# Two-layer conditioned transformer with pooling, latent attention, feed-forward and mixture of experts

A Trainium2 kernel in raw Bass, and a series of changes to it. Each change is traced through the code, then its result is given.

The kernel runs two conditioned layers over 384 tokens: a convolution and pooling mixer with a feed-forward block, then latent attention and a Fourier branch with a top-two mixture of experts. Each engine has its own program, and counting semaphores alone order them. Feed-forward and expert weights arrive by DMA in a ring of six pieces; the scalar engine's `high` rounds a piece, the vector engine's `low` stores the remainder, and the tensor engine multiplies both parts, with `hi_done`, `lo_done` and `w_used` counting pieces copied, split and released. Modulation panels 0 to 15 pass through `ada` on the tensor and vector engines, using PSUM banks 6 and 7. The expert part walks items of up to 128 tokens listed in `TAB`: one-hot matmuls gather tokens, seven units of 256 hidden columns are processed, and each item's result is scattered back into `YACC` during the next item, the last one's after the loop.

## The inputs

The reference program's inputs, by name, type and shape:

~~~text
x_prompt: float32 [1, 128, 1024]
x_sample: float32 [1, 256, 1024]
cache_ckv: float32 [1, 1, 128, 256]
cache_kpe: float32 [1, 1, 128, 64]
c: float32 [1, 1024]
c_ctx: float32 [1024]
ada_w: float32 [2, 1024, 6144]
ada_b: float32 [2, 6144]
ln_g: float32 [2, 2, 1024]
ln_b: float32 [2, 2, 1024]
ev_w_in: float32 [1, 1024, 2048]
ev_conv_w: float32 [1, 3, 512]
ev_pool_w: float32 [1, 4, 128, 128]
ev_pool_scale: float32 [1, 512]
ev_w_out: float32 [1, 1024, 1024]
ffn_w_gate: float32 [1, 1024, 2816]
ffn_w_up: float32 [1, 1024, 2816]
ffn_w_down: float32 [1, 2816, 1024]
od_w_in: float32 [1, 1024, 960]
od_q_norm: float32 [1, 384]
od_kv_norm: float32 [1, 256]
od_w_q_b: float32 [1, 384, 1536]
od_w_kv_b: float32 [1, 256, 2048]
od_fnet_w: float32 [1, 256, 256]
od_w_out: float32 [1, 1280, 1024]
moe_router: float32 [1, 1024, 8]
moe_w_gate: float32 [1, 8, 1024, 1792]
moe_w_up: float32 [1, 8, 1024, 1792]
moe_w_down: float32 [1, 8, 1792, 1024]
~~~

## The kernel

This version passes the check below. Parts that the changes do not touch are left out, as marked.

~~~python
from contextlib import ExitStack
import numpy as np
import concourse.bass as bass
from concourse import mybir
F32 = mybir.dt.float32
F32R = mybir.dt.float32r
I32 = mybir.dt.int32
ALU = mybir.AluOpType
ACT = mybir.ActivationFunctionType
AX = mybir.AxisListType
P = 128
D = 1024
KD = D // P
SEQ, DEC, PAST = 128, 256, 128
TOK = SEQ + DEC
NG = TOK // P
DEPTH = 2
CONV = 512
NPOOL = 4
WINDOWS = (2, 4, 8, 16)
FF = 2816
NF = FF // P
NH = 8
NOPE, ROPE, VD = 128, 64, 128
QR, KVR = 384, 256
FG, FGD = 4, 64
FD = FG * FGD
ODD_IN = QR + KVR + ROPE + FD
NE = 8
FFE = 1792
GRID_W = 64
ALPHA = float((2 * DEPTH) ** 0.25)
LN_EPS, RMS_EPS = 1e-5, 1e-6
SCALE = float((NOPE + ROPE) ** -0.5)
SLOT = 6144
PANEL = SLOT // KD
NPANEL = 6 * D // PANEL
UCOL = 256
UNITS_FF = FF // UCOL
UNITS_E = FFE // UCOL
CODES = 3 * NE
SCRATCH = 13600
TABLE = 16
# ... lines 44 to 49 left out
def base_constants():
    n = np.arange(P)
    row = lambda v: np.tile(np.asarray(v, np.float32)[None, :], (P, 1))
    cand = [(e, r) for e in range(NE) for r in (1, 2)]
    return columns([
# ... lines 55 to 58 left out
        ("expert", row(np.tile(np.arange(NE), NG))),
# ... lines 60 to 65 left out
def odd_constants():
# ... lines 67 to 81 left out
    return columns([
        ("cos", np.tile(np.cos(ang).T, (2, 1))),
        ("sin", np.tile(np.sin(ang).T, (2, 1))),
# ... lines 85 to 97 left out
BASE, BASE_ROWS = base_constants()
(ODD, ODD_ROWS), (DFT, DFT_ROWS) = odd_constants()
class Pieces:
    def __init__(self):
        self.n, self.landed = 0, [0] * RING
# ... lines 103 to 107 left out
    def skip(self, n, landed):
        self.n += n
        self.landed = [a + b for a, b in zip(self.landed, landed)]
class Ring:
    def __init__(self):
        self.landed, self.used, self.units = [0] * 4, [0] * 4, {}
# ... lines 114 to 119 left out
    def __init__(self, eng, sem):
        self.eng, self.sem, self.n = eng, sem, 0
# ... lines 122 to 140 left out
        r.unit(("pair", i), 3, PAIR_DMAS)
    for name, at in ((("odout", 0), 1), (("odout", 1), 2), (("ada", 15), 3), (("ada", 14), 1)):
        r.unit(name, at, 1)
    return r, before_ff, pair
NROWS = 35 + 2 * 4 * KD
EV_ORDER = (3, 0, 1, 2)
SOON = 4
RING = 6
PIECE = 1024
PAIR_DMAS = 3 + 3 + 2 + 2
def build(nc, x_prompt, x_sample, cache_ckv, cache_kpe, c, c_ctx, ada_w, ada_b, ln_g, ln_b, ev_w_in, ev_conv_w,
          ev_pool_w, ev_pool_scale, ev_w_out, ffn_w_gate, ffn_w_up, ffn_w_down, od_w_in, od_q_norm, od_kv_norm,
          od_w_q_b, od_w_kv_b, od_fnet_w, od_w_out, moe_router, moe_w_gate, moe_w_up, moe_w_down,
          base_rows, odd_rows, dft_rows, pool_inv, y_prompt, y_sample, new_ckv, new_kpe):
    ctx = ExitStack()
    with ctx:
        def sb(name, shape, dt=F32):
            return ctx.enter_context(nc.sbuf_tensor("sb_" + name, shape, dt))
        def sem(name):
            return ctx.enter_context(nc.semaphore(name))
        gate_rows = nc.dram_tensor("gate_rows", (DEPTH, 4, D), F32, kind="Internal").ap()
        WR = sb("ring", [P, 4, SLOT])
        ring_at = nc.sbuf_base - 4 * 4 * SLOT
        RAW = WR[:, 0, :].rearrange("p (r n) -> p r n", r=RING)
        WS = nc.alloc_sbuf_tensor_at("sb_split_weights", [P, RING, 2, PIECE], F32R, offset=ring_at + 4 * SLOT)
        AS = nc.alloc_sbuf_tensor_at("sb_split_acts", [P, SLOT], F32R, offset=ring_at + 12 * SLOT)
        X = sb("x", [P, NG, D])
        HT = sb("ht", [P, KD, TOK])
        GB = sb("gate_rows", [P, 2, D])
        LG = sb("ln_gain", [P, D])
        LB = sb("ln_bias", [P, D])
        T = sb("temp", [P, D])
        CST = sb("constants", [P, BASE_ROWS.shape[1]])
        MT = sb("mod_cols", [P, DEPTH, 6 * KD, 2])
        ROWS = sb("rows", [NROWS, P])
        BROWS = sb("mod_bias_rows", [DEPTH * 6 * KD, P])
        COLS = sb("cols", [P, NROWS])
        BCOLS = sb("mod_bias", [P, DEPTH * 6 * KD])
        SC = sb("silu_cond", [P, KD, 2])
        STG = sb("mod_stage", [2, 2, PANEL])
        GS = sb("gate_stage", [KD, 4, P])
        LT = T[0:NE, 0:TOK]
        ROUT = sb("router", [P, KD, NE])
        SM = sb("small", [P, 160])
        TAB = sb("item_table", [1, 1 + 2 * TABLE], I32)
        SCR = sb("scratch", [P, SCRATCH])
        scratch_at = nc.sbuf_base - 4 * SCRATCH
        PS = ctx.enter_context(nc.psum_tensor("ps", [P, 8, 512], F32))
        def cst(name, rows=P):
            at, n = BASE[name]
            return CST[0:rows, at:at + n]
# ... lines 192 to 199 left out
        ZW, UW = SEQ + DEC + 4, SEQ + DEC + 32
        UX, UB, Z, UP, ICNT, SA, SBB, CV, MIX, PW = carve(
            4 * TOK, 4 * TOK, 4 * ZW, 4 * UW, 4 * TOK, UW, UW, ZW, 8 * TOK, 4 * P)
        r4 = lambda a, n: a.rearrange("p (a n) -> p a n", a=n)
        UX, UB, Z, UP, ICNT, MIX, PW = (r4(a, n) for a, n in
                                            ((UX, 4), (UB, 4), (Z, 4), (UP, 4), (ICNT, 4), (MIX, 8), (PW, 4)))
        PP = MIX[:, 4:8, :]
        SEGZ = ((0, 1, SEQ), (SEQ, SEQ + 3, DEC))
        SEGU = ((0, 8, SEQ), (SEQ, SEQ + 24, DEC))
        SIL, HF = carve(TOK, TOK)
        HFS = nc.alloc_sbuf_tensor_at("sb_split_hidden", [P, 2, 2, TOK], F32R, offset=scratch_at + 4 * 1024)
        HX = AS[:, :].rearrange("p (s k n) -> p s k n", s=2, k=KD)
        (U, KDUP, CK, QHT, CKT, KPT, OC, FNW, GT, AT) = carve(
            NG * ODD_IN, 4 * P, KVR, 3 * TOK, 2 * 512, 512, ODD_ROWS.shape[1], 2 * FD, 2 * TOK, 4992)
        DC = AT[:, 2304:2304 + DFT_ROWS.shape[1]]
        KVN = AT[:, 3600:3600 + KVR]
        U, KDUP, QHT, CKT, FNW, GT = (r4(a, n) for a, n in ((U, NG), (KDUP, 4), (QHT, 3), (CKT, 2), (FNW, 2), (GT, 2)))
        FA = r4(AT[:, 0:2 * 768], 2)
        FT = r4(AT[:, 1536:1536 + 2 * TOK], 2)
        cut = np.cumsum([0, 2 * TOK, TOK, 256, 1024, 1024, 2 * TOK, 2 * TOK])
        QN, QP, RT, KT, VV, PB, PTB = (AT[:, int(a):int(b)] for a, b in zip(cut[:-1], cut[1:]))
        QN, KT, VV, PB, PTB = (r4(a, n) for a, n in ((QN, 2), (KT, 2), (VV, 4), (PB, 2), (PTB, 2)))
# ... lines 222 to 225 left out
        HK, YACC, PM, PG = (r4(a, n) for a, n in ((HK, NG), (YACC, NG), (PM, NG), (PG, NG)))
        XES = AS[:, 0:2 * D].rearrange("p (s n) -> p s n", s=2)
        EHS = AS[:, 2 * D:2 * D + 2 * UCOL].rearrange("p (s n) -> p s n", s=2)
        YS = AS[:, 2 * D + 2 * UCOL:4 * D + 2 * UCOL].rearrange("p (s n) -> p s n", s=2)
        PT = AS[:, 4 * D + 2 * UCOL:4 * D + 2 * UCOL + TOK]
# ... lines 231 to 253 left out
        FF_ITERS = (UNITS_FF - 1) // 2
        pieces = Pieces()
        FF_FIRST = [pieces.take(2) for _ in range(4)] + [pieces.take(1)]
        ff_n, ff_landed = pieces.n, list(pieces.landed)
        FF_UNIT_LANDED = [32 if (r - ff_n) % RING < 4 else 16 for r in range(RING)]
        pieces.skip(RING * (UNITS_FF - 1), [(UNITS_FF - 1) * v for v in FF_UNIT_LANDED])
        FF_LAST = pieces.take(1)
        E_FIRST = [pieces.take(2) for _ in range(4)]
        e_n, e_landed = pieces.n, list(pieces.landed)
        E_UNIT_LANDED = [32 if (r - e_n) % RING < 4 else 16 for r in range(RING)]
        def stream_piece(base_n, base_landed, per_unit, unit, c):
            at = (base_n + c) % RING
            return unit * RING + (base_n + c), at, unit * per_unit[at] + (base_landed[at] + per_unit[at])
# ... lines 267 to 269 left out
        FF_LAST_USED = RING * (UNITS_FF - 1) + 1
        e_used = lambda unit, c: unit * RING + (e_n - RING + c)
        GATES_AT = {7: (0, 1), 11: (2,), 15: (3,)}
        FOLDS_AT = {7: (1,), 11: (2,), 14: (3,)}
        MIXER_PANELS = -(-2 * D // PANEL)
        COMBOS = [(h, qt) for h in range(2) for qt in range(NG)]
        NC6 = len(COMBOS)
        def keys(qt):
            return (0, 1) if qt == 0 else (1, 4)
        def slot(name):
            return WR[:, ring.units[name][0], :]
        def wait_unit(eng, name):
            sl, land, _ = ring.units[name]
            eng.wait_ge(landed[sl], land)
        def more_items(eng):
            eng.wait_ge(tab_ready, 1)
            return eng.value_load(TAB[0:1, 0:1], min_val=NE - 1, max_val=TABLE - 4)
# ... lines 287 to 289 left out
        def _(sp):
# ... lines 291 to 294 left out
            def panel(dst, src, n, k, name):
                sp.dma_start(dst[:, 0:k * n].rearrange("p (k n) -> p k n", k=k),
                             src.rearrange("(k p) n -> p k n", p=P)).then_inc(landed[ring.units[name][0]], 16)
            def load(name, src):
                free(name)
                rows, n = src.shape
                panel(slot(name), src, n, rows // P, name)
            def raw_free(n, more=0):
                if isinstance(n, int) and n < RING:
                    return
                sp.wait_ge(lo_done, n - (RING - 1) + more)
            def gate_up_piece(piece, gate, up, more=0):
                n, at, _ = piece
                raw_free(n, more)
# ... lines 309 to 322 left out
            def ff_down(piece, u, b):
                down_piece(piece, fd[:, bass.ds(u, 1), b, :])
            def moe_gate_up(piece, e, u, c, more=0):
                one, rows, cols = bass.ds(e, 1), slice(2 * c * P, (2 * c + 2) * P), slice(u * UCOL, (u + 1) * UCOL)
                gate_up_piece(piece, moe_w_gate[0, one, rows, cols].rearrange("e (k p) n -> p (e k) n", p=P),
# ... lines 328 to 339 left out
            def ada(n):
                l, p = divmod(n, NPANEL)
                load(("ada", n), ada_w[l, :, p * PANEL:(p + 1) * PANEL])
# ... lines 343 to 484 left out
        def _(act):
# ... lines 486 to 499 left out
            def sqrt_ln(n):
                for g in range(NG):
                    sqrt_of(n + g, 2 * g, 1)
            def modulate(st):
                l, j = divmod(st, 2)
                act.wait_ge(mt_ready, st) if st else act.wait_ge(cols_done, MIXER_PANELS)
                for q in (0, 1, 2, 3, 5):
                    g, half = divmod(q, 2)
                    cond = min(g, 1)
                    act.wait_ge(xt_t, 2 * NG * st + q + 1)
                    for b in range(4):
                        k = half * 4 + b
                        last = nc.scalar.activation(HT[:, k, g * P:(g + 1) * P], PS[:, q, b * P:(b + 1) * P], ACT.Identity,
                                                    scale=MT[:, l, (3 * j + 1) * KD + k, cond:cond + 1],
                                                    bias=MT[:, l, 3 * j * KD + k, cond:cond + 1])
                    last.then_inc(ht_a, 1)
            modulate(0)
            for t in range(12):
                act.wait_ge(u_ps, t + 1)
                if t >= 4:
                    dst = (UX, UB)[t // 4 - 1]
                    nc.scalar.copy(dst[:, t % 4, :], PS[:, t % 4, 0:TOK]).then_inc(u_act, 1)
                else:
                    act.wait_ge(z_pad, 2)
# ... lines 524 to 532 left out
            def high(piece, used_up):
                n, at, land = piece
                act.wait_ge(raw_in[at], land)
                if used_up is not None:
                    act.wait_ge(w_used, used_up)
                nc.scalar.copy(WS[:, at, 0, :], RAW[:, at, :]).then_inc(hi_done, 1)
            def ff_hidden(f, b):
                act.wait_ge(g_ps, f + 1)
                nc.scalar.activation(SIL, PS[:, 6, 0:TOK], ACT.Silu).then_inc(sil, 1)
                act.wait_ge(ff_h, f + 1)
                nc.scalar.copy(HFS[:, b, 0, :], HF).then_inc(fh_hi, 1)
            act.wait_ge(ht_d, 2)
            act.wait_ge(ht_a, 10)
            for k in range(KD):
                if k == 0:
                    act.wait_ge(used[3], ring_before_ff[3])
                nc.scalar.copy(HX[:, 0, k, :], HT[:, k, :]).then_inc(hx_hi, 1)
            for at in (1, 2):
                act.wait_ge(used[at], ring_before_ff[at])
# ... lines 552 to 564 left out
            for q in range(2 * NG):
                h, g = divmod(q, NG)
                act.wait_ge(odi_ps, q + 1)
                nc.scalar.copy(U[:, g, h * 480:(h + 1) * 480], PS[:, q, 0:480]).then_inc(odu, 1)
            act.wait_ge(odu, 2 * NG)
            for g in range(NG):
# ... lines 571 to 589 left out
            with act.Fori(0, NH // 2) as i:
                for q in range(3):
                    act.wait_ge(pj_ps, i * 7 + q + 1)
                    nc.scalar.copy(QN[:, q, :] if q < 2 else QP, PS[:, q, 0:TOK]).then_inc(pj_a, 1)
                for cc in range(NC6 + 2):
                    if cc < NC6:
# ... lines 596 to 602 left out
                    if cc >= 2:
                        b = cc - 2
                        n = P * (keys(COMBOS[b][1])[1] - keys(COMBOS[b][1])[0])
                        act.wait_ge(pt_ps, i * NC6 + b + 1)
                        nc.scalar.copy(PTB[:, b % 2, 0:n], PS[:, 2 + b % 2, 0:n]).then_inc(pt_ready, 1)
            sqrt_ln(8)
            modulate(3)
            act.wait_ge(lgt_ps, 1)
            nc.scalar.copy(LT, PS[0:NE, 0, 0:TOK]).then_inc(lgt_sb, 1)
            act.wait_ge(kv_out, 32)
            for q in range(2 * NG):
                g, half = divmod(q, 2)
                act.wait_ge(hkt_ps, q + 1)
                nc.scalar.copy(HK[:, g, half * 512:(half + 1) * 512], PS[:, 1 + q, :]).then_inc(hk, 1)
            act.wait_ge(d_ready, 1)
            nc.scalar.activation(MS[:, 3:6], MS[:, 0:3], ACT.Exp).then_inc(ex_ready, 1)
            def dispatched(i):
                act.wait_ge(disp_ps, i + 1)
                nc.scalar.copy(XES[:, 0, :], PS[:, 4:6, :].rearrange("p a n -> p (a n)")).then_inc(xe_hi, 1)
            def y_out(i):
                act.wait_ge(yd, i)
                nc.scalar.copy(YS[:, 0, :], PS[:, 2:4, :].rearrange("p a n -> p (a n)")).then_inc(ysb, 1)
            def item(i, first):
                for u in range(UNITS_E):
                    v = i * UNITS_E + u
                    act.wait_ge(gu_ps, v + 1)
                    nc.scalar.activation(ESIL, PS[:, 0, 0:UCOL], ACT.Silu).then_inc(esil, 1)
                    if u == UNITS_E - 1:
                        dispatched(i + 1)
                    for c in range(SOON):
                        high(e_piece(v, c), e_used(v, c))
                    if u == 0 and not first:
                        y_out(i)
                    act.wait_ge(t_ps, v + 1)
                    nc.scalar.copy(EHS[:, 0, :], PS[:, 1, 0:UCOL]).then_inc(eht_hi, 1)
                    for c in range(SOON, RING):
                        high(e_piece(v, c), e_used(v, c))
            for at in (1, 2):
                act.wait_ge(used[at], ring.used[at])
            for c in range(4):
                high(E_FIRST[c], None)
            act.wait_ge(used[3], ring.used[3])
            dispatched(0)
            more = more_items(act)
            item(0, True)
            with act.Fori(0, more) as j:
                item(j + 1, False)
            y_out(more + 1)
            sqrt_ln(11)
        @block.vector
        def _(dve):
            ch = Chain(dve, dve_chain)
            V = nc.vector
            for ct in range(4):
                V.memset(Z[:, ct, :], 0.0)
                V.memset(UP[:, ct, :], 0.0).then_inc(z_pad, 1) if ct >= 2 else V.memset(UP[:, ct, :], 0.0)
            dve.wait_ge(z_pad, 2)
            dve.wait_ge(rows_t, 1)
# ... lines 661 to 666 left out
            ch(last)
            def ada(group, between={}):
                def cols(n):
                    l, p = divmod(n, NPANEL)
                    k = PANEL // P
                    at = l * 6 * KD + p * k
                    dve.wait_ge(cols_t, n + 1)
                    V.tensor_tensor(MT[:, l, p * k:(p + 1) * k, :], PS[:, 7, 384:384 + 2 * k].rearrange("p (k c) -> p k c", c=2),
                                    BCOLS[:, at:at + k].unsqueeze(2).broadcast_to([P, k, 2]), ALU.add).then_inc(cols_done, 1)
                for n in group:
                    if n > group[0]:
                        cols(n - 1)
                    dve.wait_ge(mm_a, n + 1)
                    if n >= 2:
                        dve.wait_ge(cols_t, n - 1)
                    V.tensor_copy(STG[:, n % 2, 0:384], PS[0:2, 6, 0:384]).then_inc(st_a, 1)
                    dve.wait_ge(mm_b, n + 1)
                    V.tensor_copy(STG[:, n % 2, 384:768], PS[0:2, 7, 0:384]).then_inc(st_b, 1)
                    if n in between:
                        between[n]()
                cols(group[-1])
                for n in GATES_AT.get(group[-1], ()):
                    a = slice(2 * (n % 2), 2 * (n % 2) + 2)
                    dve.wait_ge(gates_t, GATES_AT[group[-1]][-1] + 1)
                    if n >= 2:
                        dve.wait_ge(stored, 16 * (n - 1))
                    V.tensor_copy(GS[:, a, :], PS[0:KD, 6, 256 * (n % 2):256 * (n % 2) + 256].rearrange("k (a p) -> k a p", a=2))\
                        .then_inc(gates_out, 1)
                for st in FOLDS_AT.get(group[-1], ()):
                    l, j = divmod(st, 2)
                    dve.wait_ge(cols_done, group[-1] + 1)
                    lg, lb = (COLS[:, at + (st - 1) * KD:at + st * KD].unsqueeze(2).broadcast_to([P, KD, 2]) for at in (35, 67))
                    shift, scale = (MT[:, l, (3 * j + i) * KD:(3 * j + i + 1) * KD, :] for i in range(2))
                    tmp = T[:, 0:2 * KD].rearrange("p (k c) -> p k c", c=2)
                    ch(V.tensor_tensor(tmp, scale, lb, ALU.mult))
                    ch(V.tensor_tensor(shift, shift, tmp, ALU.add))
                    V.tensor_tensor(scale, scale, lg, ALU.mult).then_inc(mt_ready, 1)
# ... lines 704 to 711 left out
            def layer_norm(st, n_sd, y_of):
                dve.wait_ge(lnp_in, 48 * (st + 1))
                def residual(g):
                    x = X[:, g, :]
                    y = y_of(g)
                    if st:
                        dve.wait_ge(x_full, NG * (st - 1) + g + 1)
                    ch(V.tensor_tensor(T[:, :], y, GB[:, min(g, 1), :], ALU.mult))
                    ch(V.scalar_tensor_tensor(x, x, ALPHA, T[:, :], ALU.mult, ALU.add))
                    for b in range(2):
                        ch(V.bn_stats(SM[:, 16 + 6 * b:22 + 6 * b], X[:, g, b * 512:(b + 1) * 512]))
                    ch(V.bn_aggr(SM[:, 28 + 2 * g:30 + 2 * g], SM[:, 16:28]))
                    V.tensor_scalar(SM[:, 2 * g:2 * g + 1], SM[:, 29 + 2 * g:30 + 2 * g], LN_EPS, None, ALU.add).then_inc(var_ready, 1)
                def normalise(g):
                    x = X[:, g, :]
                    dve.wait_ge(var_ready, n_sd + g)
                    rsqrt(n_sd + g, 2 * g, 1)
                    V.tensor_scalar(x, x, SM[:, 28 + 2 * g:29 + 2 * g], SM[:, 2 * g + 1:2 * g + 2], ALU.subtract, ALU.mult)\
                        .then_inc(ln_x, 1)
                    if st == 2 * DEPTH - 1 and g:
                        dve.wait_ge(ln_x, NG * st + g + 1)
                        ch(V.tensor_tensor(x, x, LG[:, :], ALU.mult))
                        V.tensor_tensor(x, x, LB[:, :], ALU.add).then_inc(x_last, 1)
                residual(0)
                for g in range(1, NG):
                    residual(g)
                    normalise(g - 1)
                normalise(NG - 1)
            def y_psum(st):
                def y(g):
                    dve.wait_ge(y_ps, NG * st + g + 1)
                    return PS[:, 2 * g:2 * g + 2, :].rearrange("p a n -> p (a n)")
                return y
            def modulate(st):
                l, j = divmod(st, 2)
                dve.wait_ge(mt_ready, st) if st else dve.wait_ge(cols_done, MIXER_PANELS)
                dve.wait_ge(xt_t, 2 * NG * st + 5)
                for k in range(4):
                    last = V.tensor_scalar(HT[:, k, 2 * P:3 * P], PS[:, 4, k * P:(k + 1) * P],
                                           MT[:, l, (3 * j + 1) * KD + k, 1:2], MT[:, l, 3 * j * KD + k, 1:2],
                                           ALU.mult, ALU.add)
                last.then_inc(ht_d, 1)
# ... lines 754 to 777 left out
            ada(range(8, 12), {8: lambda: modulate(1), 10: split_h})
            def low(piece):
                n, at, _ = piece
                dve.wait_ge(hi_done, n + 1)
                V.tensor_tensor(WS[:, at, 1, :], RAW[:, at, :], WS[:, at, 0, :].bitcast(F32), ALU.subtract)\
                    .then_inc(lo_done, 1)
# ... lines 784 to 814 left out
            ch(V.tensor_scalar(SM[:, 67:70], SM[:, 43:46], 1.0 / KVR, RMS_EPS, ALU.mult, ALU.add))
            V.tensor_scalar(SM[:, 70:82], T[:, 101:101 + 72:6], LN_EPS, None, ALU.add).then_inc(var_ready, 1)
            dve.wait_ge(var_ready, 7)
            rsqrt(7, 64, 18)
# ... lines 819 to 842 left out
            for q in range(4):
                j, seg = divmod(q, 2)
                dve.wait_ge(f1_ps, q + 1)
                dst = FA[:, j, 0:256] if seg == 0 else FA[:, j, 256:768]
                V.tensor_copy(dst, PS[:, q, 0:256 if seg == 0 else 512]).then_inc(fa, 1)
            for j in range(2):
                dve.wait_ge(f2_ps, j + 1)
                V.tensor_copy(FT[:, j, :], PS[:, 4 + j, 0:TOK]).then_inc(ft, 1)
            for j in range(2):
                dve.wait_ge(f3_ps, j + 1)
                V.tensor_copy(GT[:, j, :], PS[:, j, 0:TOK]).then_inc(gt if j == 0 else o_ready, 1)
            per = 2 + NC6 * 2
            base = ch.n
            with dve.Fori(0, NH // 2) as i:
# ... lines 857 to 864 left out
                for cc in range(NC6 + 4):
                    if cc < NC6:
# ... lines 867 to 869 left out
                        ch(V.reduce_max(mx, PS[:, cc % 2, 0:n], AX.X))
                        V.tensor_scalar(nm, mx, -SCALE, None, ALU.mult).then_inc(nmax, 1)
                    if 1 <= cc <= NC6:
                        b = cc - 1
# ... lines 874 to 883 left out
                        V.tensor_copy(HT[:, bass.ds(i * 2 + h, 1), qt * P:(qt + 1) * P],
                                      PS[:, 4 + b % 2:5 + b % 2, 0:P]).then_inc(o_ready, 1)
            ch.n = base + per * (NH // 2)
            layer_norm(2, 8, y_psum(2))
            ada([14])
            modulate(3)
            ada([15])
            b3 = lambda a: a.unsqueeze(2).broadcast_to([P, NG, NE])
            cut = iter(range(8, 900, 24))
            take = lambda: MS[:, next(cut) + 4:][:, 0:24].rearrange("p (g e) -> p g e", g=NG)
            L, EQ, VI, K1, K2, L2, G, G2, M, PMX = (take() for _ in range(10))
            small = MS[:, 270:300]
            m1, m2, im, w1, w2 = (small[:, 3 * j:3 * j + 3] for j in range(5))
            eidx = cst("expert").rearrange("p (g e) -> p g e", g=NG)
            dve.wait_ge(lg_ps, 1)
            dve.wait_ge(kv_out, 32)
            ch(V.tensor_copy(L, PS[:, 0, TOK:TOK + 24].rearrange("p (g e) -> p g e", g=NG)))
            def best(src, m, k):
                ch(V.tensor_reduce(m, src, AX.X, ALU.max))
                ch(V.tensor_tensor(EQ, src, b3(m), ALU.is_equal))
                ch(V.scalar_tensor_tensor(VI, EQ, -100.0, eidx, ALU.mult, ALU.add))
                ch(V.tensor_reduce(im, VI, AX.X, ALU.min))
                ch(V.tensor_tensor(k, VI, b3(im), ALU.is_equal))
# ... lines 907 to 910 left out
            V.tensor_tensor(MS[:, 0:3], m2, m1, ALU.subtract).then_inc(d_ready, 1)
            V.memset(YACC.rearrange("p a n -> p (a n)"), 0.0).then_inc(cb_done, 1)
            dve.wait_ge(ex_ready, 1)
            ch(V.tensor_scalar(w1, MS[:, 3:6], 1.0, None, ALU.add))
            ch(V.reciprocal(w1, w1))
            ch(V.tensor_tensor(w2, MS[:, 3:6], w1, ALU.mult))
            ch(V.tensor_tensor(G, K1, b3(w1), ALU.mult))
            ch(V.tensor_tensor(G2, K2, b3(w2), ALU.mult))
            ch(V.tensor_tensor(G, G, G2, ALU.add))
            dve.wait_ge(m_ready, 1)
            dve.wait_ge(pos_ps, 1)
            ch(V.scalar_tensor_tensor(PMX, PS[:, 0, 0:24].rearrange("p (g e) -> p g e", g=NG), 1.0, M, ALU.add, ALU.mult))
            posa = POSA.rearrange("p (r e g) -> p r e g", r=3, e=NE)
            ga = GA.rearrange("p (r e g) -> p r e g", r=3, e=NE)
            for r in range(3):
                V.tensor_scalar(posa[:, r].rearrange("p e g -> p g e"), PMX, -1.0 - P * r, None, ALU.add)
                last = V.tensor_copy(ga[:, r].rearrange("p e g -> p g e"), G)
            last.then_inc(pos_ready, 1)
            dve.wait_ge(pos_ready, 1)
            for g in range(NG):
                last = V.tensor_scalar(PM[:, g, :], cst("iota"), POSA[:, g:g + 1], None, ALU.is_equal)
            last.then_inc(mp_ready, 1)
            for c in range(4):
                low(E_FIRST[c])
            row = lambda at, n: MS[0:1, at:at + n]
            EX, PF, IX, CB, TF = row(320, 16), row(336, 16), row(352, 16), row(370, 256), row(640, 33)
            cand = lambda name: cst(name, 1)
            for r in range(2):
                ch(V.tensor_scalar(EX.rearrange("o (e r) -> o e r", r=2)[:, :, r], PS[0:1, 0, 24:32], float(P * (r + 1)), None,
                                   ALU.is_gt))
# ... lines 941 to 954 left out
            more = more_items(dve)
            def one_hot(dst, i, signal):
                code = dve.value_load(TAB[0:1, bass.ds(i + 1, 1)] if not isinstance(i, int) else TAB[0:1, i + 1:i + 2],
                                      min_val=0, max_val=CODES - 1)
                for g in range(NG):
                    at = bass.ds(code * NG + g, 1)
                    last = V.tensor_scalar(dst[:, g, :], cst("iota"), POSA[:, at], None, ALU.is_equal)
                last.then_inc(signal, 1)
                return code
            def turned(i):
                dve.wait_ge(ptt_ps, i)
                V.tensor_copy(PT[:, :], PS[:, 6, 0:TOK]).then_inc(pt_sb, 1)
            def y_split(i):
                dve.wait_ge(ysb, i)
                V.tensor_tensor(YS[:, 1, :], PS[:, 2:4, :].rearrange("p a n -> p (a n)"), YS[:, 0, :].bitcast(F32),
                                ALU.subtract).then_inc(y_lo, 1)
            def combined(j, q, code):
                g, half = divmod(q, 2)
                y = YACC[:, g, half * 512:(half + 1) * 512]
                dve.wait_ge(cb_ps, j * 2 * NG + q + 1)
                V.scalar_tensor_tensor(y, PS[:, 6 + q % 2, :], GA[:, bass.ds(code * NG + g, 1)], y, ALU.mult, ALU.add)\
                    .then_inc(cb_done, 1)
            def dispatched(i):
                dve.wait_ge(xe_hi, i + 1)
                V.tensor_tensor(XES[:, 1, :], PS[:, 4:6, :].rearrange("p a n -> p (a n)"), XES[:, 0, :].bitcast(F32),
                                ALU.subtract).then_inc(xe_done, 1)
            def item(i, first, j=0):
                for u in range(UNITS_E):
                    v = i * UNITS_E + u
                    dve.wait_ge(esil, v + 1)
                    V.tensor_tensor(EH, ESIL, PS[:, 0, UCOL:2 * UCOL], ALU.mult).then_inc(eh, 1)
                    if u == UNITS_E - 1:
                        dispatched(i + 1)
                    for c in range(SOON):
                        low(e_piece(v, c))
                    if u == 0 and not first:
                        y_split(i)
                    dve.wait_ge(eht_hi, v + 1)
                    V.tensor_tensor(EHS[:, 1, :], PS[:, 1, 0:UCOL], EHS[:, 0, :].bitcast(F32), ALU.subtract)\
                        .then_inc(eht_lo, 1)
                    for c in range(SOON, RING):
                        low(e_piece(v, c))
                    if u == 0:
                        dve.wait_ge(disp_ps, i + 1)
                        one_hot(PM, i + 1, mp_ready)
                        code = None if first else one_hot(PG, j, pg_ready)
                    if u == 1 and not first:
                        turned(i)
                    if u in (2, 3, 4) and not first:
                        if u == 2:
                            dve.wait_ge(cb_done, j * 2 * NG + 1)
                        for q in (2 * u - 4, 2 * u - 3):
                            combined(j, q, code)
            dispatched(0)
            item(0, True)
            with dve.Fori(0, more) as j:
                item(j + 1, False, j)
            code = one_hot(PG, more, pg_ready)
            y_split(more + 1)
            turned(more + 1)
            dve.wait_ge(cb_done, more * 2 * NG + 1)
            for q in range(2 * NG):
                combined(more, q, code)
            dve.wait_ge(cb_done, more * 2 * NG + (2 * NG + 1))
            layer_norm(3, 11, lambda g: YACC[:, g, :])
        @block.tensor
        def _(pe):
# ... lines 1022 to 1026 left out
            tr(PS[:, 0, 0:NROWS], ROWS[:, :], ident[0:NROWS, 0:NROWS]).then_inc(rows_t, 1)
            def ada(group, after=None, between={}):
                def turn(n):
                    pe.wait_ge(st_a, n + 1)
                    pe.wait_ge(st_b, n + 1)
                    for k in range(PANEL // P):
                        last = tr(PS[:, 7, 384 + 2 * k:386 + 2 * k], STG[:, n % 2, k * P:(k + 1) * P], ident[0:2, 0:2])
                        if k == 0:
                            release(last, ("ada", n))
                    last.then_inc(cols_t, 1)
                for n in group:
                    w = slot(("ada", n)).rearrange("p (k n) -> p k n", k=KD)
                    wait_unit(pe, ("ada", n))
                    if n:
                        pe.wait_ge(st_a, n)
                    for h in range(2):
                        if h and n > group[0]:
                            pe.wait_ge(cols_done, n)
                        for k in range(KD):
                            if (h, k) == (0, 4) and n > group[0]:
                                turn(n - 1)
                            last = mm(PS[0:2, 6 + h, 0:384], SC[:, k, :], w[:, k, h * 384:(h + 1) * 384],
                                      start=(k == 0), stop=(k == KD - 1))
                            if (n, h, k) == (group[0], 0, 0) and after:
                                release(last, after)
                        last.then_inc((mm_a, mm_b)[h], 1)
                    if n in between:
                        between[n]()
                turn(group[-1])
                pe.wait_ge(cols_done, group[-1] + 1)
                for n in GATES_AT.get(group[-1], ()):
                    l, j = divmod(n, 2)
                    for cond in range(2):
                        at = (2 * j + cond) * P
                        last = tr(PS[0:KD, 6, at:at + P], MT[:, l, (3 * j + 2) * KD:(3 * j + 3) * KD, cond], ident)
                    last.then_inc(gates_t, 1)
            def release(ins, name):
                ins.then_inc(used[ring.units[name][0]], 1)
            def x_turned(st, after=None):
                for q in range(2 * NG):
                    g, half = divmod(q, 2)
                    if half == 0:
                        pe.wait_ge(ln_x, NG * (st - 1) + g + 1) if st else pe.wait_ge(x_in, 32)
                    for b in range(4):
                        k = half * 4 + b
# ... lines 1072 to 1075 left out
            def h_ready(st):
                pe.wait_ge(ht_a, 5 * (st + 1))
                pe.wait_ge(ht_d, st + 1)
# ... lines 1079 to 1081 left out
            for t in range(16):
# ... lines 1083 to 1093 left out
                if t == 11:
                    pe.wait_ge(pw_in, 16)
                    for g in range(NPOOL):
# ... lines 1097 to 1099 left out
                        mm(PS[:, 6 + g % 2, 0:TOK], PW[:, g, :], PP[:, g, :], start=True, stop=True).then_inc(pm_ps, 1)
            def project_out(units, per, lhs, ready, after=None):
                n = len(units) * per
                for k in range(n):
# ... lines 1104 to 1131 left out
            def halves(buf, *at):
                return buf[(slice(None), 0) + at], buf[(slice(None), 1) + at]
# ... lines 1134 to 1136 left out
            def down_w(piece, h):
                return tuple(WS[:, piece[1], part, h * 512:(h + 1) * 512] for part in range(2))
            def ff_gate_up(f, b, four):
                if not (isinstance(f, int) and f == 0):
                    pe.wait_ge(ff_h, f)
                for j, sig in enumerate((g_ps, up_ps)):
                    for k in range(KD):
# ... lines 1144 to 1150 left out
                        if (b, j, k % 2) == (1, 1, 1) and k < KD - 1:
                            last.then_inc(w_used, 1)
                    last.then_inc(sig, 1)
            def ff_down(f, b, piece, start=False, stop=False, after=False):
                pe.wait_ge(fh_lo, f + 1)
                pe.wait_ge(lo_done, piece[0] + 1)
                for g in range(NG):
                    for h in range(2):
                        left = tuple(HFS[:, b, part, g * P:(g + 1) * P] for part in range(2))
                        first, last = product(PS[:, 2 * g + h, :], left, down_w(piece, h), start, stop)
                        if after and (g, h) == (0, 0):
                            first.then_inc(w_used, 1)
                    if stop:
                        last.then_inc(y_ps, 1)
                if not stop:
                    last.then_inc(w_used, 1)
            pe.wait_ge(gates_out, 3)
            ff_gate_up(0, 0, FF_FIRST[0:4])
            ff_gate_up(1, 1, FF_FIRST[0:4])
# ... lines 1170 to 1240 left out
            with pe.Fori(0, NH // 2) as i:
# ... lines 1242 to 1264 left out
                for cc in range(NC6 + 3):
                    if cc < NC6:
# ... lines 1267 to 1272 left out
                        if cc == 0:
                            first.then_inc(used[3], 1)
                        mm(PS[:, cc % 2, 0:hi - lo], QP[h * ROPE:(h + 1) * ROPE, qt * P:(qt + 1) * P],
                           KPT[h * ROPE:(h + 1) * ROPE, lo:hi], start=False, stop=True).then_inc(s_ps, 1)
# ... lines 1277 to 1303 left out
            for k in range(KD):
                last = mm(PS[0:NE, 0, 0:TOK], ROUT[:, k, :], HT[:, k, :], start=(k == 0), stop=(k == KD - 1))
            last.then_inc(lgt_ps, 1)
            for q in range(2 * NG):
                if q == 5:
                    pe.wait_ge(gates_out, 4)
                if q == 1:
                    pe.wait_ge(lgt_sb, 1)
                    for g in range(NG):
                        last = tr(PS[:, 0, TOK + g * NE:TOK + (g + 1) * NE], LT[:, g * P:(g + 1) * P], ident[0:NE, 0:NE])
# ... lines 1314 to 1319 left out
            mask = MS[:, 8 + 4 + 8 * 24:8 + 4 + 9 * 24].rearrange("p (g e) -> p g e", g=NG)
            for g in range(NG + 1):
                for b in range(min(g + 1, NG)):
                    m = cst("before") if b == g else cst("ones")
                    last = mm(PS[:, 0, g * NE:(g + 1) * NE], m, mask[:, b, :], start=(b == 0), stop=(b == min(g, NG - 1)))
            last.then_inc(pos_ps, 1)
            pe.wait_ge(pos_ready, 1)
            def dispatch(i):
                pe.wait_ge(mp_ready, i + 1)
                if not (isinstance(i, int) and i == 0):
                    pe.wait_ge(xe_done, i)
                for k in range(KD):
                    for g in range(NG):
                        last = mm(PS[:, 4 + k // 4, (k % 4) * P:(k % 4 + 1) * P], HK[:, g, k * P:(k + 1) * P], PM[:, g, :],
                                  start=(g == 0), stop=(g == NG - 1))
                last.then_inc(disp_ps, 1)
            def gate_up(i, u):
                if not (isinstance(i, int) and i == 0 and u == 0):
                    pe.wait_ge(eh, i * UNITS_E + u)
                for k in range(KD):
                    if isinstance(i, int) and i == 0 and u == 0:
                        piece = E_FIRST[k // 2]
                    else:
                        piece = e_piece(i * UNITS_E + u - 1, k // 2)
                    if k % 2 == 0:
                        pe.wait_ge(lo_done, piece[0] + 1)
                    _, last = product(PS[:, 0, :], halves(XES, slice(k * P, (k + 1) * P)),
                                      gate_up_w(piece, k, slice(0, 2 * UCOL)), k == 0, k == KD - 1)
                    if k % 2 and k < KD - 1:
                        last.then_inc(w_used, 1)
                last.then_inc(gu_ps, 1)
            def down(i, u, after=True):
                pe.wait_ge(eht_lo, i * UNITS_E + u + 1)
                if u == 0 and not (isinstance(i, int) and i == 0):
                    pe.wait_ge(y_lo, i)
                for b in range(2):
                    piece = e_piece(i * UNITS_E + u, 4 + b)
                    pe.wait_ge(lo_done, piece[0] + 1)
                    for h in range(2):
                        first, last = product(PS[:, 2 + h, :], halves(EHS, slice(b * P, (b + 1) * P)), down_w(piece, h),
                                              u == 0 and b == 0, u == UNITS_E - 1 and b == 1)
                        if after and (b, h) == (0, 0):
                            first.then_inc(w_used, 1)
                    if b == 0 or u < UNITS_E - 1:
                        last.then_inc(w_used, 1)
                if u == UNITS_E - 1:
                    last.then_inc(yd, 1)
            def turn_selection(i):
                pe.wait_ge(pg_ready, i)
                for g in range(NG):
                    last = tr(PS[:, 6, g * P:(g + 1) * P], PG[:, g, :], ident)
                last.then_inc(ptt_ps, 1)
            def combine(i, j, chunks):
                if chunks[0] == 0:
                    pe.wait_ge(y_lo, i)
                    pe.wait_ge(pt_sb, i)
                for q in chunks:
                    g, half = divmod(q, 2)
                    if q >= 2:
                        pe.wait_ge(cb_done, j * 2 * NG + q)
                    for part in range(2):
                        last = mm(PS[:, 6 + q % 2, :], PT[:, g * P:(g + 1) * P], YS[:, part, half * 512:(half + 1) * 512],
                                  start=(part == 0), stop=(part == 1))
                    last.then_inc(cb_ps, 1)
            def item(i, first, j=0):
                for u in range(UNITS_E):
                    if u == 0:
                        pe.wait_ge(xe_done, i + 1)
                    gate_up(i, u)
                    if u == 0 and not first:
                        down(j, UNITS_E - 1)
                    if u > 0:
                        down(i, u - 1)
                    if u == 1 and not first:
                        pe.wait_ge(cb_done, j * 2 * NG + 1)
                        turn_selection(i)
                    if u in (2, 3, 4) and not first:
                        combine(i, j, (2 * u - 4, 2 * u - 3))
                    if u == 2:
                        dispatch(i + 1)
                    pe.wait_ge(eh, i * UNITS_E + u + 1)
                    for b in range(2):
                        last = tr(PS[:, 1, b * P:(b + 1) * P], EH[:, b * P:(b + 1) * P], ident)
                        if (u, b) == (0, 0):
                            last.then_inc(w_used, 1)
                    last.then_inc(t_ps, 1)
            dispatch(0)
            more = more_items(pe)
            item(0, True)
            with pe.Fori(0, more) as j:
                item(j + 1, False, j)
            down(more, UNITS_E - 1, after=False)
            pe.wait_ge(cb_done, more * 2 * NG + 1)
            turn_selection(more + 1)
            combine(more + 1, more, range(2 * NG))
_INS = ["x_prompt", "x_sample", "cache_ckv", "cache_kpe", "c", "c_ctx", "ada_w", "ada_b", "ln_g", "ln_b", "ev_w_in",
# ... lines 1416 to 1418 left out
_OUTS = [(1, SEQ, D), (1, DEC, D), (1, 1, SEQ, KVR), (1, 1, SEQ, ROPE)]
def kernel(**inputs):
# ... lines 1421 to 1426 left out
    for name, a in given.items():
        arrays[f"in_{name}"] = a
        args.append(nc.dram_tensor(f"in_{name}", a.shape, mybir.dt.from_np(a.dtype), kind="ExternalInput").ap())
    for i, shape in enumerate(_OUTS):
        args.append(nc.dram_tensor(f"out_{i}", shape, F32, kind="ExternalOutput").ap())
# ... lines 1432 to 1435 left out
~~~

## The check

Each version is built for the chip and then run in the instruction-level simulator with its race detector on. The run must end, and the outputs must be finite and agree with the reference within bounds. A version can fail by a data race (a PSUM bank conflict among them), a semaphore race, a deadlock, NaN or inf, wrong values, a read of memory that it has not written, or a refusal by the build. The simulator fills memory that was never written with NaN and refuses most reads of bytes that still belong to an earlier tile.

## Change 1, to the kernel above

~~~diff
--- before.py
+++ after.py
@@ -887,7 +887,6 @@
             layer_norm(2, 8, y_psum(2))
             ada([14])
             modulate(3)
-            ada([15])
             b3 = lambda a: a.unsqueeze(2).broadcast_to([P, NG, NE])
             cut = iter(range(8, 900, 24))
             take = lambda: MS[:, next(cut) + 4:][:, 0:24].rearrange("p (g e) -> p g e", g=NG)
@@ -897,7 +896,7 @@
             eidx = cst("expert").rearrange("p (g e) -> p g e", g=NG)
             dve.wait_ge(lg_ps, 1)
             dve.wait_ge(kv_out, 32)
-            ch(V.tensor_copy(L, PS[:, 0, TOK:TOK + 24].rearrange("p (g e) -> p g e", g=NG)))
+            ch(V.tensor_copy(L, PS[:, 0, 0:24].rearrange("p (g e) -> p g e", g=NG)))
             def best(src, m, k):
                 ch(V.tensor_reduce(m, src, AX.X, ALU.max))
                 ch(V.tensor_tensor(EQ, src, b3(m), ALU.is_equal))
@@ -917,6 +916,7 @@
             ch(V.tensor_tensor(G, K1, b3(w1), ALU.mult))
             ch(V.tensor_tensor(G2, K2, b3(w2), ALU.mult))
             ch(V.tensor_tensor(G, G, G2, ALU.add))
+            ada([15])
             dve.wait_ge(m_ready, 1)
             dve.wait_ge(pos_ps, 1)
             ch(V.scalar_tensor_tensor(PMX, PS[:, 0, 0:24].rearrange("p (g e) -> p g e", g=NG), 1.0, M, ALU.add, ALU.mult))
~~~

The change moves the vector engine's `ada([15])` from before the router's top-two selection to after `G` is summed, and makes the copy into `L` read `PS[:, 0, 0:24]` instead of columns from `TOK`. Two things are to be checked: whether the tensor engine can reach `lg_ps` without the signals of `ada([15])`, and whether the columns copied into `L` are those where the transposes of `LT` put the logits.

`turn(15)` on the tensor engine opens with `pe.wait_ge(st_a, n + 1)`, 16. Panels 0 to 14 give 15; the vector engine's `ada([15])` holds the sixteenth, and also the fourth `gates_out`. The tensor engine waits for that `gates_out` at `q == 5`, and the `gates_t` it rests on follows `turn(15)`, so `turn(15)` stands ahead of `q == 5`.

The vector engine now passes `lg_ps` and `ex_ready` before `ada([15])`. With `turn(15)` ahead of the `LT` transposes, the tensor engine halts at `st_a` 15 and the vector engine at `lg_ps` 0, each holding the other's signal. A `turn(15)` between those transposes and `q == 5` opens nothing: `ex_ready` follows six `HK` copies, the sixth `hkt_ps` follows `gates_out` 4, and that follows `ex_ready`.

The transposes write columns from `TOK + g * NE`, 384 to 407; columns 0 to 23 carry expert-major logits in partitions 0 to 7. The altered copy is a second fault, but it stands behind `lg_ps`, and values count only in a run that ends.

Verdict: it deadlocks.

Result: the version deadlocked.

~~~text
DeadlockException: Deadlock detected!
simulate(): machine quiescent with 6 timeline(s) still parked — deadlock:
  Core 0: DVE waits for PE, PE waits for DVE.
  The program has branches, so an instruction said to be still to come may never run.
  Core 0: DVE is stuck at I-2938 (EventSemaphore, just before kernel.py:899): lg_ps (Sem181) is 0 and must be >= 1. PE I-5303 (Matmult, kernel.py:1313) would add 1, but comes 24 instructions after I-5275, where PE is stuck.
  Core 0: PE is stuck at I-5275 (EventSemaphore, just before kernel.py:1033): st_a (Sem127) is 15 and must be >= 16. DVE I-2981 (TensorCopy, kernel.py:682) would add 1, but comes 23 instructions after I-2938, where DVE is stuck.
[cut]
~~~

## Change 2, to the kernel above

~~~diff
--- before.py
+++ after.py
@@ -629,21 +629,21 @@
                     nc.scalar.activation(ESIL, PS[:, 0, 0:UCOL], ACT.Silu).then_inc(esil, 1)
                     if u == UNITS_E - 1:
                         dispatched(i + 1)
-                    for c in range(SOON):
+                    for c in range(2):
                         high(e_piece(v, c), e_used(v, c))
                     if u == 0 and not first:
                         y_out(i)
                     act.wait_ge(t_ps, v + 1)
                     nc.scalar.copy(EHS[:, 0, :], PS[:, 1, 0:UCOL]).then_inc(eht_hi, 1)
-                    for c in range(SOON, RING):
+                    for c in range(2, RING):
                         high(e_piece(v, c), e_used(v, c))
+            more = more_items(act)
             for at in (1, 2):
                 act.wait_ge(used[at], ring.used[at])
             for c in range(4):
                 high(E_FIRST[c], None)
             act.wait_ge(used[3], ring.used[3])
             dispatched(0)
-            more = more_items(act)
             item(0, True)
             with act.Fori(0, more) as j:
                 item(j + 1, False)
~~~

On the scalar engine, each expert unit makes two `high` copies instead of four before its `EHS` copy, and `more_items(act)` moves ahead of the `E_FIRST` copies. Two things are to be checked: whether `tab_ready` can be reached without the scalar engine's `high(E_FIRST[c])`, and whether the vector engine's four `low` calls before `eht_hi` get their `hi_done` without waiting on themselves.

`more_items` waits for `tab_ready` and loads the number of items after the first from `TAB`. Which extra items exist is decided by `EX`, and the vector engine computes `EX` below `for c in range(4): low(E_FIRST[c])`. The feed-forward block takes 5 + 60 + 1 = 66 pieces, so `E_FIRST[0]` is piece 66 and its `low` waits for `hi_done` 67. The scalar engine's `high(E_FIRST[0])` gives that count, and it now stands below `more_items(act)`. The scalar engine waits for `tab_ready` 1, the vector engine for `hi_done` 67 with 66 counted, and the table stays unbuilt. That circle closes before any expert unit starts.

In unit `v` the vector engine's third `low` needs a `high` that follows the `EHS` copy. That copy waits for `t_ps` at `v + 1`, which needs `eh` at `v + 1`, and the vector engine raises `eh` before its four `low` calls. The unit's own `eht_lo` is not needed for it, so this place holds. `tab_ready` alone stops the engines.

Verdict: it deadlocks.

Result: the version deadlocked.

~~~text
DeadlockException: Deadlock detected!
simulate(): machine quiescent with 19 timeline(s) still parked — deadlock:
  core 0 I-1028: parked on SemWait { wait: SyncWait { sync_type: semaphore, id: 146, ant_name: Some("ln_x"), wait_mode: sem_ge_imm, wait_value: Some(10), wait_reg: None }, receive_overhead_ns: 35 }
  core 0 I-1030: parked on DeviceAcquire { device: Engine { engine: Pool, component: WAIT_STAGE }, role: OTHER, parts: DeviceParts { mask: 65535, mode: 0 } }
  core 0 I-1481: parked on SemWait { wait: SyncWait { sync_type: semaphore, id: 188, ant_name: Some("tab_ready"), wait_mode: sem_ge_imm, wait_value: Some(1), wait_reg: None }, receive_overhead_ns: 4 }
[cut]
~~~

## Change 3, to the kernel above

~~~diff
--- before.py
+++ after.py
@@ -144,7 +144,6 @@
     return r, before_ff, pair
 NROWS = 35 + 2 * 4 * KD
 EV_ORDER = (3, 0, 1, 2)
-SOON = 4
 RING = 6
 PIECE = 1024
 PAIR_DMAS = 3 + 3 + 2 + 2
@@ -629,13 +628,13 @@
                     nc.scalar.activation(ESIL, PS[:, 0, 0:UCOL], ACT.Silu).then_inc(esil, 1)
                     if u == UNITS_E - 1:
                         dispatched(i + 1)
-                    for c in range(SOON):
+                    for c in range(2):
                         high(e_piece(v, c), e_used(v, c))
                     if u == 0 and not first:
                         y_out(i)
                     act.wait_ge(t_ps, v + 1)
                     nc.scalar.copy(EHS[:, 0, :], PS[:, 1, 0:UCOL]).then_inc(eht_hi, 1)
-                    for c in range(SOON, RING):
+                    for c in range(2, RING):
                         high(e_piece(v, c), e_used(v, c))
             for at in (1, 2):
                 act.wait_ge(used[at], ring.used[at])
@@ -917,6 +916,8 @@
             ch(V.tensor_tensor(G, K1, b3(w1), ALU.mult))
             ch(V.tensor_tensor(G2, K2, b3(w2), ALU.mult))
             ch(V.tensor_tensor(G, G, G2, ALU.add))
+            for c in range(4):
+                low(E_FIRST[c])
             dve.wait_ge(m_ready, 1)
             dve.wait_ge(pos_ps, 1)
             ch(V.scalar_tensor_tensor(PMX, PS[:, 0, 0:24].rearrange("p (g e) -> p g e", g=NG), 1.0, M, ALU.add, ALU.mult))
@@ -930,8 +931,6 @@
             for g in range(NG):
                 last = V.tensor_scalar(PM[:, g, :], cst("iota"), POSA[:, g:g + 1], None, ALU.is_equal)
             last.then_inc(mp_ready, 1)
-            for c in range(4):
-                low(E_FIRST[c])
             row = lambda at, n: MS[0:1, at:at + n]
             EX, PF, IX, CB, TF = row(320, 16), row(336, 16), row(352, 16), row(370, 256), row(640, 33)
             cand = lambda name: cst(name, 1)
@@ -964,7 +963,6 @@
             def turned(i):
                 dve.wait_ge(ptt_ps, i)
                 V.tensor_copy(PT[:, :], PS[:, 6, 0:TOK]).then_inc(pt_sb, 1)
-            def y_split(i):
                 dve.wait_ge(ysb, i)
                 V.tensor_tensor(YS[:, 1, :], PS[:, 2:4, :].rearrange("p a n -> p (a n)"), YS[:, 0, :].bitcast(F32),
                                 ALU.subtract).then_inc(y_lo, 1)
@@ -979,38 +977,34 @@
                 V.tensor_tensor(XES[:, 1, :], PS[:, 4:6, :].rearrange("p a n -> p (a n)"), XES[:, 0, :].bitcast(F32),
                                 ALU.subtract).then_inc(xe_done, 1)
             def item(i, first, j=0):
+                dve.wait_ge(disp_ps, i + 1)
+                one_hot(PM, i + 1, mp_ready)
+                code = None if first else one_hot(PG, j, pg_ready)
                 for u in range(UNITS_E):
                     v = i * UNITS_E + u
                     dve.wait_ge(esil, v + 1)
                     V.tensor_tensor(EH, ESIL, PS[:, 0, UCOL:2 * UCOL], ALU.mult).then_inc(eh, 1)
                     if u == UNITS_E - 1:
                         dispatched(i + 1)
-                    for c in range(SOON):
+                    for c in range(2):
                         low(e_piece(v, c))
                     if u == 0 and not first:
-                        y_split(i)
+                        turned(i)
                     dve.wait_ge(eht_hi, v + 1)
                     V.tensor_tensor(EHS[:, 1, :], PS[:, 1, 0:UCOL], EHS[:, 0, :].bitcast(F32), ALU.subtract)\
                         .then_inc(eht_lo, 1)
-                    for c in range(SOON, RING):
+                    for c in range(2, RING):
                         low(e_piece(v, c))
-                    if u == 0:
-                        dve.wait_ge(disp_ps, i + 1)
-                        one_hot(PM, i + 1, mp_ready)
-                        code = None if first else one_hot(PG, j, pg_ready)
-                    if u == 1 and not first:
-                        turned(i)
-                    if u in (2, 3, 4) and not first:
-                        if u == 2:
+                    if u in (1, 2, 3) and not first:
+                        if u == 1:
                             dve.wait_ge(cb_done, j * 2 * NG + 1)
-                        for q in (2 * u - 4, 2 * u - 3):
+                        for q in (2 * u - 2, 2 * u - 1):
                             combined(j, q, code)
             dispatched(0)
             item(0, True)
             with dve.Fori(0, more) as j:
                 item(j + 1, False, j)
             code = one_hot(PG, more, pg_ready)
-            y_split(more + 1)
             turned(more + 1)
             dve.wait_ge(cb_done, more * 2 * NG + 1)
             for q in range(2 * NG):
@@ -1323,6 +1317,7 @@
                     m = cst("before") if b == g else cst("ones")
                     last = mm(PS[:, 0, g * NE:(g + 1) * NE], m, mask[:, b, :], start=(b == 0), stop=(b == min(g, NG - 1)))
             last.then_inc(pos_ps, 1)
+            pe.wait_ge(gates_out, 4)
             pe.wait_ge(pos_ready, 1)
             def dispatch(i):
                 pe.wait_ge(mp_ready, i + 1)
@@ -1368,6 +1363,8 @@
                 pe.wait_ge(pg_ready, i)
                 for g in range(NG):
                     last = tr(PS[:, 6, g * P:(g + 1) * P], PG[:, g, :], ident)
+                    if g == 0:
+                        last.then_inc(w_used, 1)
                 last.then_inc(ptt_ps, 1)
             def combine(i, j, chunks):
                 if chunks[0] == 0:
@@ -1388,19 +1385,18 @@
                     gate_up(i, u)
                     if u == 0 and not first:
                         down(j, UNITS_E - 1)
+                        pe.wait_ge(cb_done, j * 2 * NG + 1)
+                        turn_selection(i)
                     if u > 0:
                         down(i, u - 1)
-                    if u == 1 and not first:
-                        pe.wait_ge(cb_done, j * 2 * NG + 1)
-                        turn_selection(i)
-                    if u in (2, 3, 4) and not first:
-                        combine(i, j, (2 * u - 4, 2 * u - 3))
+                    if u in (1, 2, 3) and not first:
+                        combine(i, j, (2 * u - 2, 2 * u - 1))
                     if u == 2:
                         dispatch(i + 1)
                     pe.wait_ge(eh, i * UNITS_E + u + 1)
                     for b in range(2):
                         last = tr(PS[:, 1, b * P:(b + 1) * P], EH[:, b * P:(b + 1) * P], ident)
-                        if (u, b) == (0, 0):
+                        if first and (u, b) == (0, 0):
                             last.then_inc(w_used, 1)
                     last.then_inc(t_ps, 1)
             dispatch(0)
~~~

The change splits each unit's pieces two and four, moves `low(E_FIRST)` and the one-hots earlier, merges `y_split` into `turned`, and advances selection and combination by one unit. Two things are to be checked: whether `w_used` rises in the order and number that `e_used` counts, and whether `turn_selection`, `turned` and `combine` wait on each other without a cycle or an early overwrite of `PT` or `YS`.

`e_used` climbs by `RING`, 6, per unit. In units 1 to 6 `gate_up` adds three to `w_used` (k = 1, 3, 5) and `down(i, u - 1)` three: its first product, `b == 0` and `b == 1`. At unit 0 of a later item `gate_up` adds three, `down(j, UNITS_E - 1)` two, and the `g == 0` transpose of `turn_selection` the sixth, behind both `down` pieces. In the first item the transpose of `EH` still releases the fourth `E_FIRST` piece. Matmuls complete in program order (the Trainium skill, TensorE page), so number and order both match.

`turn_selection(i)` needs `cb_done` 6j + 1 and `pg_ready` i. The vector engine raises `pg_ready` before its unit loop, behind `disp_ps` i + 1 from an earlier dispatch. `turned(i)` then takes `ptt_ps`, and `ysb` from `y_out`, whose `yd` precedes the turn; nothing returns to the turn, so there is no cycle. `combine` at unit 1 waits for `y_lo` and `pt_sb`. `PT` is rewritten after the next `ptt_ps` and `YS` after the next `yd`, both behind unit 3's `combine`.

Verdict: it passes the check.

Result: the version passed the check.

## Change 4, on top of change 3

~~~diff
--- before.py
+++ after.py
@@ -1317,7 +1317,6 @@
                     m = cst("before") if b == g else cst("ones")
                     last = mm(PS[:, 0, g * NE:(g + 1) * NE], m, mask[:, b, :], start=(b == 0), stop=(b == min(g, NG - 1)))
             last.then_inc(pos_ps, 1)
-            pe.wait_ge(gates_out, 4)
             pe.wait_ge(pos_ready, 1)
             def dispatch(i):
                 pe.wait_ge(mp_ready, i + 1)
~~~

The change removes the tensor engine's wait for `gates_out` to reach 4 that stands between the `pos_ps` signal and the wait on `pos_ready`. Two things are to be checked: whether another wait orders the vector engine's copy of bank 6 into `GS` before the tensor engine next writes that bank, and whether `turn_selection` and `combine` write bank 6 only after its earlier readers are done.

Each copy from bank 6 into `GS` adds one to `gates_out`. `GATES_AT` puts gates 0 and 1 at panel 7, gate 2 at panel 11 and gate 3 at panel 15, so a count of 4 means that the last copy has completed. The tensor engine also meets `pe.wait_ge(gates_out, 4)` at `q == 5`, ahead of the data that the scalar engine reads as `PS[:, 1 + q, :]`, bank 6; the router uses bank 0, and `q` 0 to 4 use banks 1 to 5. The removed wait stood later in the same program, where the count is already 4, so the ordering is whole.

The reader of bank 6 for `q` 5 is the last `HK` copy. ScalarE's queue is strict FIFO (the Trainium skill, PSUM page), so `ex_ready` follows it; `pos_ready` follows `ex_ready`, and the tensor engine waits for `pos_ready`. `turn_selection` waits for `cb_done` 6j + 1, covering all earlier `combined` reads. `combine` writes bank 6 at `q` 0 after `pt_sb`, at 2 after 6j + 2 and at 4 after 6j + 4, which the reads of `q` 0 and 2 give.

Verdict: it passes the check.

Result: the version passed the check.

## Change 5, on top of change 4

~~~diff
--- before.py
+++ after.py
@@ -896,7 +896,7 @@
             eidx = cst("expert").rearrange("p (g e) -> p g e", g=NG)
             dve.wait_ge(lg_ps, 1)
             dve.wait_ge(kv_out, 32)
-            ch(V.tensor_copy(L, PS[:, 0, TOK:TOK + 24].rearrange("p (g e) -> p g e", g=NG)))
+            ch(V.tensor_copy(L, PS[:, 0, 0:24].rearrange("p (g e) -> p g e", g=NG)))
             def best(src, m, k):
                 ch(V.tensor_reduce(m, src, AX.X, ALU.max))
                 ch(V.tensor_tensor(EQ, src, b3(m), ALU.is_equal))
~~~

The change makes the vector engine's copy into `L` read columns 0 to 23 of PSUM bank 0 instead of the 24 columns that begin at `TOK`. Two things are to be checked: whether the columns read are those where the transposes of `LT` leave the token-major logits, and whether every partition of `PS[:, 0, 0:24]` holds defined router data when `lg_ps` is reached.

The router matmul writes `PS[0:NE, 0, 0:TOK]`: eight partitions, one per expert, with tokens 0 to 383 along the columns. The scalar engine copies that block to `LT`, and three transposes write `PS[:, 0, TOK + g * NE:TOK + (g + 1) * NE]`, columns 384 to 407, one token per partition and eight experts per group. The copy into `L` now reads columns 0 to 23, where no transpose of `LT` lands. Partition 5, for instance, receives expert 5's logits for tokens 0 to 23 in place of three tokens' eight logits.

Partitions 8 to 127 of those columns lie outside the router matmul's output. The Trainium skill's PSUM page says that bytes a matmul does not write keep their old data, and `modulate(3)` has read bank 0 as turned activations, so finite activations sit there. `lg_ps` still orders the read, so nothing races or goes undefined. `best` then picks experts from these values, `w1` and `w2` come from their differences, and `POSA` and `GA` send tokens to wrong experts with wrong weights. Both token outputs go through `YACC` and come out wrong.

Verdict: it gives wrong values.

Result: the version gave wrong values.

~~~text
output 0 (1, 128, 1024): relative error 7.291e-02 (under 2e-2 is asked for); farthest at (0, 58, 555): 0.781683087348938 for 1.7621768712997437
output 1 (1, 256, 1024): relative error 6.861e-02 (under 2e-2 is asked for); farthest at (0, 66, 369): -0.6329895257949829 for -1.3198550939559937
output 2 (1, 1, 128, 256): relative error 7.388e-07 (under 2e-2 is asked for); farthest at (0, 0, 112, 76): 0.8851085305213928 for 0.8851045966148376
output 3 (1, 1, 128, 64): relative error 7.417e-07 (under 2e-2 is asked for); farthest at (0, 0, 101, 15): -3.3414230346679688 for -3.3414273262023926
~~~
